# A change to a kernel

A Trainium2 kernel in raw Bass. Each change is traced through the code before it is run; then its result is given, and at the end why.

## The inputs

From the reference program:

~~~python
D_MODEL = 1024
BATCH = 1
SEQ = 512
DEPTH = 2
HEAD_DIM = 64
GROUP_HEADS = 4
GROUP_WIDTH = GROUP_HEADS * HEAD_DIM
N_MIXERS = 4
MIX_WIDTH = N_MIXERS * GROUP_WIDTH
DIFF_HALF = HEAD_DIM // 2
MLSTM_CHUNK = 64
MLSTM_CONV = 4
HGRN_KEY = 64
HGRN_CHUNK = 16
NSA_KV_DIM = HEAD_DIM
CMP_LEN = 32
CMP_STRIDE = 16
SEL_BLOCK = 64
SEL_TOPK = 16
WINDOW = 512
Q_BLOCK = 128
N_GROUPS = 4
EXPERTS_PER_GROUP = 8
TOPK_IN_GROUP = 2
D_EXPERT = 256
EPS = 1e-6
NEG_INF = -1e30
LB_FLOOR = 1e-30
F32 = jnp.float32
IN_WIDTHS = (
    GROUP_WIDTH, GROUP_WIDTH, GROUP_WIDTH,
    GROUP_WIDTH, GROUP_WIDTH, GROUP_WIDTH, GROUP_HEADS, GROUP_HEADS, GROUP_WIDTH,
    GROUP_HEADS * HGRN_KEY, GROUP_HEADS * HGRN_KEY, GROUP_WIDTH, GROUP_WIDTH,
    GROUP_WIDTH, 6 * NSA_KV_DIM, 3 * GROUP_HEADS,
)
IN_COLS = sum(IN_WIDTHS)
kernel_name = "hymba_style_diffattn_mlstm_hgrn2_nsa_hmoe"
~~~

The reference program's inputs, by name, type and shape:

~~~text
x: float32 [1, 512, 1024]
norm_mix: float32 [2, 1024]
norm_ffn: float32 [2, 1024]
w_in: float32 [2, 1024, 3476]
w_out: float32 [2, 1024, 1024]
diff_q_gain: float32 [2, 32]
diff_k_gain: float32 [2, 32]
diff_lambda: float32 [2, 4, 32]
diff_sub_gain: float32 [2, 4, 64]
mlstm_conv: float32 [2, 4, 512]
mlstm_gate_bias: float32 [2, 2, 4]
mlstm_out_gain: float32 [2, 4, 64]
hgrn_lower_bounds: float32 [2, 256]
hgrn_out_gain: float32 [2, 4, 64]
nsa_cmp_pos: float32 [2, 2, 32, 64]
nsa_cmp_w1: float32 [2, 2, 2048, 64]
nsa_cmp_w2: float32 [2, 2, 64, 64]
nsa_q_gain: float32 [2, 64]
nsa_k_gain: float32 [2, 3, 64]
nsa_out_gain: float32 [2, 4, 64]
moe_w_group: float32 [2, 1024, 4]
moe_b_group: float32 [2, 4]
moe_w_expert: float32 [2, 1024, 32]
moe_b_expert: float32 [2, 32]
moe_w_gate: float32 [2, 4, 8, 1024, 256]
moe_w_up: float32 [2, 4, 8, 1024, 256]
moe_w_down: float32 [2, 4, 8, 256, 1024]
~~~

## The kernel

This version passes the check below. Parts that the changes do not touch are left out, as marked.

~~~python
import math
from contextlib import ExitStack
import numpy as np
import concourse.bass as bass
from concourse import mybir
F32 = mybir.dt.float32
I32 = mybir.dt.int32
ALU = mybir.AluOpType
ACT = mybir.ActivationFunctionType
AX = mybir.AxisListType
LAYERS, SEQ, DIM = 2, 512, 1024
P = 128
NC = SEQ // P
KD = DIM // P
HEADS, HD = 4, 64
GW = HEADS * HD
HALF = HD // 2
IN_COLS = 3476
EPS = 1e-6
NEG = -1e30
CMP_LEN, CMP_STRIDE = 32, 16
NCMP = (SEQ - CMP_LEN) // CMP_STRIDE + 1
EXPERTS, GROUPS, PER_GROUP, FF = 32, 4, 8, 256
HB = 32
NB = SEQ // HB
LEVELS = 5
LN_SPLIT = 2.0 ** 50
AQ, AK, AV, BV, BI, BF, BO, CI, CG, DQ, KS, VS, KW, VW, DG, PW = (
    0, 256, 512, 768, 1024, 1028, 1032, 1288, 1544, 1800, 2056, 2120, 2184, 2248, 2312, 2324)
W_IN = [(0, 512), (2824, 384), (3208, 268), (512, 256), (768, 512), (1800, 512), (1280, 260), (1540, 260),
        (2312, 512)]
PROJ = [
# ... lines 33 to 42 left out
LOADS = len(W_IN) + 2
R_DQ, R_DK, R_NQ, R_NK, R_OG, R_BG, R_BE, R_LAM, RW = 0, 32, 64, 128, 320, 1344, 1348, 1380, 1508
C_NM, C_NF, C_CONV, C_POS, C_LB, C_GB, CW = 0, 8, 16, 32, 64, 68, 70
K_ID, K_LVL, K_CAUS, K_CMPB, K_CMPV, K_SEG, K_IOTA = (
    0, 128, 896, 1024, 1520, 1644, 2156)
K_SLOT, K_BLK, K_THR, K_UP, K_FOLD, K_T2, K_T4, K_HALF, K_OOB, K_MASK, K_WAIT, KW_ALL = (
    2164, 2292, 2344, 2352, 2480, 2544, 2552, 2560, 2561, 2562, 2568, 2620)
MAPS = []
# ... lines 51 to 53 left out
NSA_Q = (0, 1, 4, 5)
# ... lines 55 to 57 left out
ITERS = [(2 * h + m, c) for h in range(HEADS) for c in range(NC) for m in range(2)]
PAIRED = len(ITERS)
ITERS += [(m, c) for m in range(2 * HEADS, 4 * HEADS) for c in range(NC)]
UNITS = [(i, i + 1) for i in range(0, PAIRED, 2)] + [(i,) for i in range(PAIRED, len(ITERS))]
UNIT_OF = {i: n for n, u in enumerate(UNITS) for i in u}
QK_COPIES = [[(("h", 4 * j + i), i) for i in range(4)] for j in range(2)] + \
# ... lines 64 to 66 left out
ST = 1624
SLOTS = 64
BLOCKS = 48
TABW = BLOCKS + 4
OUTSIDE = 8192
PEEL = 32
RING = 6
WOFF = [0, 512, 896, 1152]
ROOTS = 5
def attention_order():
    out = []
    for k in range(-1, len(UNITS) + 2):
        if k + 1 < len(UNITS):
            out += [("S", i) for i in UNITS[k + 1]]
        if 0 <= k - 1 < len(UNITS):
            out.append(("T", k - 1))
        if 0 <= k - 2:
            out.append(("O", k - 2))
        if k in (2, 4):
            out += [(("cp", "co")[k // 4], c) for c in range(NC)]
    return out
def psum_plan():
    at, n = {}, 0
    def add(key):
        nonlocal n
        at[key] = n
        n += 1
# ... lines 94 to 148 left out
class Steps:
    def __init__(self, eng, own):
        self.eng, self.own, self.n = eng, own, {}
    def count(self, ins, sem):
        ins.then_inc(sem, 1)
        self.n[id(sem)] = self.n.get(id(sem), 0) + 1
        return self.n[id(sem)]
    def then(self, ins, sem=None):
        sem = self.own if sem is None else sem
        self.eng.wait_ge(sem, self.count(ins, sem))
def build(nc, d, out):
    ctx = ExitStack()
    with ctx:
        def sb(name, shape, dt=F32):
            return ctx.enter_context(nc.sbuf_tensor(name, shape, dt))
        def sem(name):
            return ctx.enter_context(nc.semaphore(name))
        X = sb("X", [P, NC, DIM])
        K = sb("K", [P, KW_ALL])
        R = sb("R", [P, RW])
        C = sb("C", [P, CW])
        M = sb("area", [P, 43104])
        st = sb("stats", [P, ST])
        def area(a, shape):
            n = int(np.prod(shape))
            v = M[:, a:a + n]
            if len(shape) == 2:
                v = v.rearrange("p (a b) -> p a b", a=shape[0])
            if len(shape) == 3:
                v = v.rearrange("p (a b c) -> p a b c", a=shape[0], b=shape[1])
            return v
# ... lines 180 to 184 left out
        QKT = area(25680, [8, SEQ])
# ... lines 186 to 197 left out
        WT = area(25680, [2, 1280])
        D = area(28240, [2, SEQ])
        E = area(35932, [2, SEQ])
# ... lines 201 to 207 left out
        A = area(31836, [HEADS, SEQ])
        St = area(21584, [2, 16, P])
        ysq = area(35932, [NC, 3 * GW])
        hsq = area(25680, [NC, GW])
        wgu = [area(a, [2, KD, FF]) for a in (0, 6144, 25680, 31824, 39008, 17488)]
        wdn = [area(a, [2, DIM]) for a in (4096, 10240, 29776, 35920, 13392, 15440)]
        h2n = area(17488, [NC, DIM])
        waste = area(21584, [NC, DIM])
        gi = area(12288, [TABW]).bitcast(I32)
        si = area(12340, [TABW]).bitcast(I32)
        ebt = area(12392, [TABW])[0:1, :].bitcast(I32)
        sil = area(12444, [2, P])
        actT = area(12700, [2, P])
        rt = area(12956, [NC, 36])
        wr = area(13100, [KD, 36])
        rtmp = area(37968, [16 * EXPERTS])
        hots = area(38480, [NC, 2 * EXPERTS])
        hots8 = area(38480, [2 * NC, EXPERTS])
        rk = area(38736, [NC + 1, EXPERTS])
        nblk = area(38896, [EXPERTS])
        bend = area(38928, [EXPERTS])
        bst = area(38960, [EXPERTS])
        hg = area(21584, [2, 512])
        hgT = area(22608, [2, 4, P])
        au = area(23632, [2, 512])
        ysb = area(24656, [2, 512])
        oslot = area(22608, [2 * NC, P])
        oblk = area(23632, [2 * NC, 3, TABW])
        selsum = area(24880, [NC, EXPERTS])
        tab = area(25008, [3, TABW])
        yc = area(25680, [NC, 2 * DIM])
        ident = K[:, K_ID:K_ID + P]
        caus = K[:, K_CAUS:K_CAUS + P]
        index = sb("index", [P, 2, 2], I32)
        psum = [ctx.enter_context(nc.psum_tensor(f"bank{i}", [P, 512], F32)) for i in range(8)]
        at = psum_plan()
        at_st = [0]
        def small(*shape):
            n = int(np.prod(shape))
            v = st[:, at_st[0]:at_st[0] + n]
            at_st[0] += n
            if len(shape) == 2:
                v = v.rearrange("p (a b) -> p a b", a=shape[0])
            if len(shape) == 3:
                v = v.rearrange("p (a b c) -> p a b c", a=shape[0], b=shape[1])
            return v
        Hd, posb, Kc, KcT, Vc = small(2, NCMP), small(2), small(2, HD), small(NCMP), small(HD)
        nmax, psumcol, fac = small(len(ITERS)), small(len(ITERS)), small(len(ITERS))
# ... lines 256 to 261 left out
        dec = small(2, NB)
        nopcell, tmp = small(1), sb("scratch", [P, 2 * HD])
        rbest, rsecond, rmark, gprob, rx1 = (small(NC) for _ in range(5))
        ghot, rx0 = small(NC, GROUPS), small(NC, GROUPS)
# ... lines 266 to 270 left out
        which = small(2 * NC)
        wait = small(TABW)[0:1, :].bitcast(I32)
        oblk8 = small(2 * NC, EXPERTS)
        assert at_st[0] <= ST
        names = """h2_ready h2_out sel_ready ob_ready route_ready x_new const_in par_in w1_in bias_in wr_in out_done
            act_own dve_own ss mean root h_ready qkn_ready ck_n cs_x cs_e cs_p mixed gsig exp_done
            lam_d lam_e conv_m silu_m gate_a gate_b gate_r en_d vm_ready md me w_ready
            lb_a lb_b hsig hF hln hx he hqk hst hq_in sq ysq y_ready rt_x rt_e""".split()
        s = {n: sem(n) for n in names}
        full = [sem(f"bank_full{i}") for i in range(8)]
        free = [sem(f"bank_free{i}") for i in range(8)]
        x_in = [sem(f"x_in{c}") for c in range(NC)]
        yc_in = [sem(f"yc_in{c}") for c in range(NC)]
        w_in_sem = [sem(f"w_in{i}") for i in range(2)]
        moe = [{n: sem(f"{n}_{l}") for n in """tr_full tr_copied au_full au_copied fold_full silu_done act_ready
            y_full y_copied gather0 gather1 scatter0 scatter1 gather_index scatter_index""".split()
                + [f"{n}{i}" for n in ("gu_in", "dn_in") for i in range(RING)]}
               for l in range(LAYERS)]
        h_rows = nc.dram_tensor("h_rows", (2 * SEQ, 512), F32, kind="Internal").ap()
        y_rows = nc.dram_tensor("y_rows", (4 * SEQ, 512), F32, kind="Internal").ap()
        def take(eng, key):
            n = at[key]
            if n >= 8:
                eng.wait_ge(free[n % 8], n // 8)
            return psum[n % 8]
        def filled(ins, key):
            ins.then_inc(full[at[key] % 8], 1)
        def ready(eng, key):
            n = at[key]
            eng.wait_ge(full[n % 8], n // 8 + 1)
            return psum[n % 8]
        def release(ins, key):
            ins.then_inc(free[at[key] % 8], 1)
        def copied(eng, key):
            n = at[key]
            eng.wait_ge(free[n % 8], n // 8 + 1)
        def x_ready(eng, l, c=NC - 1):
            if l:
                eng.wait_ge(s["x_new"], NC * (l - 1) + c + 1)
            else:
                eng.wait_ge(x_in[c], 16)
        def pairs(eng, l):
            eng.wait_ge(s["route_ready"], l + 1)
            return eng.value_load(ebt[0:1, BLOCKS:BLOCKS + 1], min_val=1, max_val=(BLOCKS - PEEL) // 2)
        def gathered(e, u):
            return 16 * (e // 2 + 1) if isinstance(e, int) else e * 8 + (16 - 8 * u)
        def slot(e, u):
            return e % RING if isinstance(e, int) else PEEL % RING + u
        def blocks(eng, more, step):
            for e in range(PEEL):
                step(e, e % 2, e // RING + 1)
            with eng.Fori(0, more) as turn:
                for u in range(2):
                    step(turn * 2 + (PEEL + u), u, turn + (PEEL // RING + 1))
        def scratch(l):
            j = (l * LOADS + len(W_IN) - 1) % 2
            return probs[j], negSs[j]
        def qk_tile(where):
            return (hT if where[0] == "h" else QKT)[:, where[1], :]
        PTILES = []
# ... lines 331 to 334 left out
        def ptile(l, g, kind, what, c):
            return (l, "pn", g, c) if kind == "n" else (l, "pt", what)
        LAST_OF = {g: ptile(0, *[(t[0], t[1], t[4], t[5]) for t in PTILES if t[0] == g][-1])[1:]
                   for g in range(len(PROJ))}
        def projected(eng, l, groups):
            for g in groups:
                for t in [t for t in PTILES if t[0] == g][-4:]:
                    copied(eng, ptile(l, g, t[1], t[4], t[5]))
        block = ctx.enter_context(nc.Block())
        @block.sync
        def _(sp):
            for c in range(NC):
                sp.dma_start(X[:, c, :], d["x"][P * c:P * (c + 1), :]).then_inc(x_in[c], 16)
            sp.dma_start(K[:, :], d["constants"]).then_inc(s["const_in"], 16)
            def load_in(l, n):
                j = l * LOADS + n
# ... lines 351 to 359 left out
                        ready(sp, (l, "O", len(UNITS) - 1))
                    src = d["w_out"][l, :, a:a + w].rearrange("(k p) n -> p k n", p=P)
                sp.dma_start(wring[:, j % 2, :, 0:w], src).then_inc(w_in_sem[j % 2], 16)
            def gate_up(l, e, u, x, emptied):
                m = moe[l]
                if emptied is not None:
                    sp.wait_ge(m["au_full"], emptied)
                i = slot(e, u)
                for j, name in enumerate(("moe_w_gate", "moe_w_up")):
                    sp.dma_start(wgu[i][:, j],
                                 d[name][l, x].rearrange("e (p k) f -> p (e k) f", p=P)).then_inc(m[f"gu_in{i}"], 16)
            def down(l, e, u, x, emptied):
                m = moe[l]
                if emptied is not None:
                    sp.wait_ge(m["y_full"], emptied)
                i = slot(e, u)
                sp.dma_start(wdn[i][:, :, :], d["moe_w_down"][l, x].rearrange("e (k p) f -> p (e k) f", p=P)) \
                    .then_inc(m[f"dn_in{i}"], 16)
            def fixed(e):
                return slice(e, e + 1)
            def load_first(l):
                for k in range(KD):
                    ready(sp, (l, "yt", k))
                for e in range(4):
                    gate_up(l, e, e % 2, fixed(e), None)
                    down(l, e, e % 2, fixed(e), None)
            def load_second(l):
                down(l, 4, 0, fixed(4), None)
                down(l, 5, 1, fixed(5), None)
                ready(sp, (l, "rt"))
                gate_up(l, 4, 0, fixed(4), None)
                sp.wait_ge(s["h2_out"], 16 * (l + 1))
                gate_up(l, 5, 1, fixed(5), None)
            def load_experts(l):
# ... lines 394 to 400 left out
                with sp.Fori(0, more) as turn:
                    for u in range(2):
                        e = turn * 2 + (PEEL + u)
                        x = bass.ds(sp.value_load(ebt[0:1, bass.ds(e, 1)], min_val=0, max_val=EXPERTS - 1), 1)
                        emptied = sp.value_load(wait[0:1, bass.ds(e, 1)], min_val=PEEL - RING + 1, max_val=BLOCKS)
                        gate_up(l, e, u, x, emptied)
                        down(l, e, u, x, emptied)
                sp.wait_ge(m["y_full"], PEEL - 2)
                if l + 1 < LAYERS:
                    for i in range(2):
                        load_in(l + 1, i)
                for u in range(2):
                    sp.wait_ge(m[f"scatter{u}"], more * 16 + 8 * PEEL)
                for c in range(NC):
                    sp.dma_start(yc[:, c, :], y_rows[4 * P * c:4 * P * (c + 1), :]
# ... lines 416 to 448 left out
        def _(pe):
            def to_channels(l, name, src):
                for k in range(KD):
                    t = take(pe, (l, name, k))
                    for c in range(NC):
                        last = pe.transpose(t[:, c * P:(c + 1) * P], src[:, c, k * P:(k + 1) * P], ident)
                    filled(last, (l, name, k))
            def loaded(j):
                pe.wait_ge(w_in_sem[j % 2], 16 * (j // 2 + 1))
# ... lines 458 to 489 left out
            def compress_out(l):
                for j in range(2):
                    t = take(pe, (l, "cc", j))
                    copied(pe, (l, "ch", j))
                    filled(pe.matmul(t[0:NCMP, 0:HD], Hd[0:HD, j, :], w2[0:HD, j, :], start=True, stop=True),
                           (l, "cc", j))
            def compress_keys(l):
                t = take(pe, (l, "ck"))
                pe.wait_ge(s["ck_n"], l + 1)
                filled(pe.transpose(t[:, 0:NCMP], Kc[0:NCMP, :, :].rearrange("p a b -> p (a b)"),
                                    ident[0:NCMP, 0:NCMP]), (l, "ck"))
            def compressed_scores(l):
                copied(pe, (l, "ck"))
                for o in range(2):
                    t = take(pe, (l, "cs", o))
                    for c in range(NC):
                        for i in range(2):
                            n = (2 * c + i) * NCMP
                            last = pe.matmul(t[:, n:n + NCMP], QKT[:, NSA_Q[2 * i + o], c * P:(c + 1) * P],
                                             KcT[:, :], start=True, stop=True)
                    filled(last, (l, "cs", o))
# ... lines 511 to 545 left out
            def gate_rows(l):
                for name, a in (("gi", BI), ("gf", BF)):
                    t = take(pe, (l, name))
                    for c in range(NC):
                        last = pe.transpose(t[0:HEADS, c * P:(c + 1) * P], Pn[:, c, a:a + HEADS], ident)
                    filled(last, (l, name))
            def gate_columns(l):
                t = take(pe, (l, "gc"))
                pe.wait_ge(s["gate_r"], l + 1)
                for n, row in enumerate((gA, gMt)):
                    for c in range(NC):
                        last = pe.transpose(t[:, 16 * n + HEADS * c:16 * n + HEADS * c + HEADS],
                                            row[:, c * P:(c + 1) * P], ident[0:HEADS, 0:HEADS])
                filled(last, (l, "gc"))
# ... lines 560 to 623 left out
            def route(l):
# ... lines 625 to 638 left out
                for i in range(2 * NC):
                    last = pe.matmul(t[:, 0:3 * TABW], oslot[:, i, :],
                                     oblk[:, i, :, :].rearrange("p a b -> p (a b)"),
                                     start=(i == 0), stop=(i == 2 * NC - 1))
                filled(last, (l, "rb"))
            def experts(l):
                m = moe[l]
                more = pairs(pe, l)
                for i in range(8):
                    last = max(v for v in at.values() if v % 8 == i and v <= at[(l, "rb")])
                    pe.wait_ge(free[i], last // 8 + 1)
                def turn_tokens(e, u):
                    pe.wait_ge(m[f"gather{u}"], gathered(e, u))
                    if not isinstance(e, int) or e >= 2:
                        pe.wait_ge(m["tr_copied"], e - 1)
                    for k in range(4):
                        last = pe.transpose(psum[u][:, k * P:(k + 1) * P], hg[:, u, k * P:(k + 1) * P], ident)
                    last.then_inc(m["tr_full"], 1)
                def down(e, u, n):
                    static = isinstance(e, int)
                    pe.wait_ge(m["act_ready"], e + 1)
                    i = slot(e, u)
                    pe.wait_ge(m[f"dn_in{i}"], n * 16)
                    if not static or e >= 2:
                        pe.wait_ge(m["y_copied"], e - 1)
                    for k in range(2):
                        for j in range(2):
                            last = pe.matmul(psum[6 + u][SLOTS * j:SLOTS * (j + 1), :],
                                             actT[:, u, SLOTS * k:SLOTS * (k + 1)],
                                             wdn[i][:, k, 512 * j:512 * (j + 1)], start=(k == 0), stop=(k == 1),
                                             tile_position=(0, SLOTS * j))
                    last.then_inc(m["y_full"], 1)
                def step(e, u, n):
                    static = isinstance(e, int)
                    pe.wait_ge(m["tr_copied"], e + 1)
                    i = slot(e, u)
                    pe.wait_ge(m[f"gu_in{i}"], n * 32)
                    if not static or e >= 2:
                        pe.wait_ge(m["au_copied"], e - 1)
                    for k in range(4):
                        for j in range(2):
                            last = pe.matmul(psum[2 + u][SLOTS * j:SLOTS * (j + 1), :],
                                             hgT[:, u, k, SLOTS * j:SLOTS * (j + 1)], wgu[i][:, :, 4 * j + k, :],
                                             start=(k == 0), stop=(k == 3), tile_position=(0, SLOTS * j))
                    last.then_inc(m["au_full"], 1)
                    turn_tokens(e + 1, 1 - u)
                    if static and e >= 1:
                        down(e - 1, 1 - u, (e - 1) // RING + 1)
                    if not static and u:
                        down(e - 1, 0, n)
                    pe.wait_ge(m["au_copied"], e + 1)
                    if not static or e >= 2:
                        pe.wait_ge(m["act_ready"], e - 1)
                    for k in range(4):
                        last = pe.matmul(psum[4 + u][:, SLOTS * k:SLOTS * (k + 1)], au[:, u, k * P:(k + 1) * P],
                                         K[:, K_FOLD:K_FOLD + SLOTS], start=True, stop=True)
                    last.then_inc(m["fold_full"], 1)
                    if e == PEEL - 1 if static else u:
                        down(e, u, n)
                turn_tokens(0, 0)
                blocks(pe, more, step)
                pe.wait_ge(m["gather1"], more * 16 + (8 * PEEL + 16))
                pe.wait_ge(m["gather_index"], more * 2 + (PEEL + 3))
            pe.wait_ge(s["const_in"], 16)
            for l in range(LAYERS):
                pe.wait_ge(s["h_ready"], l + 1)
                to_channels(l, "ht", tok)
                for k in range(KD):
                    copied(pe, (l, "ht", k))
                project(l, (0, 1, 2, 3, 4))
# ... lines 709 to 718 left out
                to_channels(l, "qk", tok)
                for k in range(KD):
                    copied(pe, (l, "qk", k))
                compressed_scores(l)
# ... lines 723 to 735 left out
                for c in range(NC):
                    for j in range(2):
                        w = wring[:, (l * LOADS + len(W_IN) + j) % 2]
                        t = take(pe, (l, "wo", c, j))
                        for k in range(KD):
                            last = pe.matmul(t[:, :], hT[:, k, c * P:(c + 1) * P], w[:, k, :],
                                             start=(k == 0), stop=(k == KD - 1))
                        filled(last, (l, "wo", c, j))
                pe.wait_ge(s["h2_ready"], l + 1)
                to_channels(l, "h2", h2n)
                for k in range(KD):
                    copied(pe, (l, "h2", k))
                pe.wait_ge(s["wr_in"], 32 * (l + 1))
                t = take(pe, (l, "rt"))
                for c in range(NC):
                    for k in range(KD):
                        last = pe.matmul(t[:, 36 * c:36 * c + 36], hT[:, k, c * P:(c + 1) * P], wr[:, k, :],
                                         start=(k == 0), stop=(k == KD - 1))
                filled(last, (l, "rt"))
                route(l)
                experts(l)
        @block.gpsimd
        def _(pool):
            last_h_row, last_y_row = pool.to_reg(2 * SEQ - 1), pool.to_reg(4 * SEQ - 1)
            for l in range(LAYERS):
                m = moe[l]
                more = pairs(pool, l)
                pool.wait_ge(s["h2_out"], 16 * (l + 1))
                def next_column(table, i, e, u, done, filled):
                    if not isinstance(e, int) or e >= 1:
                        pool.wait_ge(m[f"{done}{1 - u}"], gathered(e - 1, 1 - u))
                    pool.wait_ge(m[filled], e + 1)
                    pool.tensor_copy(index[:, i, 1 - u:2 - u], table[:, bass.ds(e + 1, 1)]).then_inc(m[filled], 1)
                def gather(e, u):
                    if not isinstance(e, int) or e >= 2:
                        pool.wait_ge(m["tr_full"], e - 1)
                    next_column(gi, 0, e, u, "gather", "gather_index")
                    pool.indirect_dma_start(
                        out=hg[:, u, :], out_offset=None, in_=h_rows,
                        in_offset=bass.IndirectOffsetOnAxis(ap=index[:, 0, u:u + 1], axis=0),
                        bounds_check=last_h_row, oob_is_err=False).then_inc(m[f"gather{u}"], 16)
                def scatter(e, u):
                    pool.wait_ge(m["y_copied"], e + 1)
                    next_column(si, 1, e, u, "scatter", "scatter_index")
                    pool.indirect_dma_start(
                        out=y_rows, out_offset=bass.IndirectOffsetOnAxis(ap=index[:, 1, u:u + 1], axis=0),
                        in_=ysb[:, u, :], in_offset=None,
                        bounds_check=last_y_row, oob_is_err=False).then_inc(m[f"scatter{u}"], 16)
                def step(e, u, _):
                    gather(e + 2, u)
                    if not isinstance(e, int) or e >= 2:
                        scatter(e - 2, u)
                for i, table in enumerate((gi, si)):
                    pool.tensor_copy(index[:, i, 0:1], table[:, 0:1]) \
                        .then_inc(m[("gather_index", "scatter_index")[i]], 1)
                for e in range(2):
                    gather(e, e)
                blocks(pool, more, step)
                for u in range(2):
                    scatter(more * 2 + (PEEL - 2 + u), u)
        @block.scalar
        def _(act):
            sc = Steps(act, s["act_own"])
            def squares(l, first):
                for c in range(NC):
                    if first:
                        x_ready(act, l, c)
                    else:
                        for j in range(2):
                            copied(act, (l, "wo", c, j))
                    act.activation((tok if first else waste)[:, c, :], X[:, c, :], ACT.Square,
                                   accum_out=ms[:, c:c + 1]).then_inc(s["ss"], 1)
            def root(l, u, a):
                act.wait_ge(s["mean"], ROOTS * l + u + 1)
                act.activation(a, a, ACT.Sqrt).then_inc(s["root"], 1)
            def evens(l, name, col):
                for k in range(0, KD, 2):
                    t = ready(act, (l, name, k))
                    if name == "qk":
                        for where, mask in QK_COPIES[k]:
                            scale = 1.0 if mask is None else K[:, K_MASK + mask:K_MASK + mask + 1]
                            ins = act.activation(qk_tile(where), t[:, :], ACT.Copy, scale=scale)
                    elif col is None:
                        ins = act.activation(hT[:, k, :], t[:, :], ACT.Copy)
                    else:
                        ins = act.activation(hT[:, k, :], t[:, :], ACT.Copy, scale=C[:, col + k:col + k + 1])
                    release(ins, (l, name, k))
            def copies(l, groups):
                for g, kind, a, n, what, c, vector in PTILES:
# ... lines 825 to 828 left out
                    if kind == "n":
                        ins = act.activation(Pn[:, c, what:what + n], t[:, 0:n], ACT.Copy)
                    elif what[0] == "m":
                        ins = act.activation(mraw[:, int(what[1]), 3:], t[:, :], ACT.Copy)
                    else:
                        ins = act.activation(hqf[:, int(what[1]), :], t[:, :], ACT.Copy)
                    release(ins, key)
            def gates(l, a, n):
                act.activation(Pn[:, :, a:a + n], Pn[:, :, a:a + n], ACT.Sigmoid).then_inc(s["gsig"], 1)
            def experts(l):
                m = moe[l]
                more = pairs(act, l)
                def outputs(e, u):
                    act.wait_ge(m["y_full"], e + 1)
                    if not isinstance(e, int) or e >= 2:
                        act.wait_ge(m[f"scatter{u}"], gathered(e - 2, u))
                    act.activation(ysb[:, u, :], psum[6 + u][:, :], ACT.Copy).then_inc(m["y_copied"], 1)
                def step(e, u, _):
                    static = isinstance(e, int)
                    act.wait_ge(m["au_full"], e + 1)
                    if not static or e >= 2:
                        act.wait_ge(m["fold_full"], e - 1)
                    act.activation(au[:, u, :], psum[2 + u][:, :], ACT.Copy).then_inc(m["au_copied"], 1)
                    if e >= 1 if static else u:
                        outputs(e - 1, 1 - u)
                    act.wait_ge(m["fold_full"], e + 1)
                    if not static or e >= 2:
                        act.wait_ge(m["act_ready"], e - 1)
                    act.activation(sil[:, u, :], psum[4 + u][:, 0:P], ACT.Silu).then_inc(m["silu_done"], 1)
                    if e == PEEL - 1 if static else u:
                        outputs(e, u)
                blocks(act, more, step)
            act.wait_ge(s["const_in"], 16)
            for l in range(LAYERS):
                squares(l, True)
                root(l, 0, ms[:, 0:NC])
                act.wait_ge(s["par_in"], 32 * (l + 1))
# ... lines 866 to 873 left out
                for j in range(2):
                    t = ready(act, (l, "ch", j))
                    sc.then(act.activation(posb[0:HD, j:j + 1], t[0:HD, NCMP:NCMP + 1], ACT.Copy))
                    release(act.activation(Hd[0:HD, j, :], t[0:HD, 0:NCMP], ACT.Gelu_apprx_tanh,
                                           bias=posb[0:HD, j:j + 1]), (l, "ch", j))
# ... lines 879 to 886 left out
                act.wait_ge(s["conv_m"], l + 1)
                act.activation(mqk[:, :, :], mqk[:, :, :], ACT.Silu).then_inc(s["silu_m"], 1)
                projected(act, l, (5,))
                hq = hqf[:, 0:2, :]
                act.activation(hq, hq, ACT.Silu).then_inc(s["hsig"], 1)
                copies(l, (8,))
                evens(l, "qk", None)
# ... lines 894 to 954 left out
        def _(dve):
            sv = Steps(dve, s["dve_own"])
            then = sv.then
            def inv_root(l, u, a):
                dve.wait_ge(s["root"], ROOTS * l + u + 1)
                then(dve.reciprocal(rs[:a.shape[0], 0:a.shape[1]], a))
            def normalise(l, u, dst, sig):
                dve.wait_ge(s["ss"], NC * (2 * l + (u == 4) + 1))
                dve.tensor_scalar(ms[:, 0:NC], ms[:, 0:NC], 1.0 / DIM, EPS, ALU.mult, ALU.add).then_inc(s["mean"], 1)
                inv_root(l, u, ms[:, 0:NC])
                for c in range(NC):
                    x = X[:, c, :]
                    if u == 4:
                        x = x.rearrange("p (q k) -> p k q", k=KD)
                    ins = dve.tensor_scalar(dst[:, c, :] if u == 0 else dst[:, c, :].rearrange("p (k q) -> p k q", k=KD),
                                            x, rs[:, c:c + 1], None, ALU.mult)
                ins.then_inc(sig, 1)
            def odds(l, name, col):
                for k in range(1, KD, 2):
# ... lines 974 to 1004 left out
            def mul(o, a, c):
                return dve.tensor_tensor(o, a, c, ALU.mult)
# ... lines 1007 to 1040 left out
            def differential_lambda(l):
                v = R[:, R_LAM:R_LAM + 4 * HALF].rearrange("p (a b w) -> p a b w", a=2, b=2)
                then(mul(tmp[:, 0:2 * HALF].rearrange("p (a w) -> p a w", a=2), v[:, :, 0, :], v[:, :, 1, :]))
                dve.tensor_reduce(lam4, tmp[:, 0:2 * HALF].rearrange("p (a w) -> p a w", a=2), AX.X, ALU.add) \
                    .then_inc(s["lam_d"], 1)
                dve.wait_ge(s["lam_e"], l + 1)
                then(dve.tensor_tensor(lam, lam4[:, 1:2], lam4[:, 0:1], ALU.subtract))
                then(dve.tensor_scalar(lam, lam, -(0.8 - 0.6 * math.exp(-0.3 * l)), None, ALU.add))
# ... lines 1049 to 1063 left out
            def compress_keys(l):
                t = ready(dve, (l, "ck"))
                release(dve.tensor_copy(KcT[:, :], t[:, 0:NCMP]), (l, "ck"))
            def compressed_scores(l):
                bc = K[:, K_CMPB:K_CMPB + 16 * NCMP].rearrange("p (a n) -> p a n", n=NCMP)
                for o in range(2):
                    t = ready(dve, (l, "cs", o))
                    release(dve.tensor_tensor(Sc[:, o::2, :], t[:, 0:8 * NCMP].rearrange("p (a n) -> p a n", n=NCMP),
                                              bc[:, o::2, :], ALU.add), (l, "cs", o))
                for o in range(2):
                    copied(dve, (l, "cs", o))
                then(dve.tensor_reduce(cmx[:, :], Sc[:, :, :], AX.X, ALU.max))
                dve.tensor_tensor(Sc[:, :, :], Sc[:, :, :],
                                  cmx.rearrange("p (a o) -> p a o", o=1).to_broadcast([P, 16, NCMP]),
                                  ALU.subtract).then_inc(s["cs_x"], 1)
            def compressed_probabilities(l):
                dve.wait_ge(s["cs_e"], l + 1)
                dve.wait_ge(s["gsig"], 3 * (l + 1))
                then(dve.tensor_reduce(cfac[:, :], Sc[:, :, :], AX.X, ALU.add))
                then(dve.reciprocal(cfac[:, :], cfac[:, :]))
                f = cfac.rearrange("p (c h) -> p c h", c=NC)
                then(mul(f, f, Pn[:, :, DG:DG + 12:3]))
                S4 = Sc[:, :, :].rearrange("p (c h) n -> p c h n", c=NC)
                V4 = K[:, K_CMPV:K_CMPV + NC * NCMP].rearrange("p (c o n) -> p c o n", c=NC, o=1)
                then(mul(S4, S4, V4.to_broadcast([P, NC, HEADS, NCMP])))
                mul(Sc[:, :, :], Sc[:, :, :], cfac.rearrange("p (a o) -> p a o", o=1).to_broadcast([P, 16, NCMP])) \
                    .then_inc(s["cs_p"], 1)
            def compressed_turned(l):
                for c in range(NC):
                    t = ready(dve, (l, "cp", c))
                    release(dve.tensor_copy(PcT[0:NCMP, HEADS * c:HEADS * (c + 1), :],
                                            t[0:NCMP, :].rearrange("p (h q) -> p h q", h=HEADS)), (l, "cp", c))
            def compressed_outputs(l):
                for c in range(NC):
                    t = ready(dve, (l, "co", c))
                    release(dve.tensor_copy(tok[:, c, 768:1024], t[:, 0:GW]), (l, "co", c))
# ... lines 1100 to 1102 left out
                def negated(i):
                    m, c = ITERS[i]
                    n = (c + 1) * P
                    t = ready(dve, (l, "S", i))
                    if i >= 4:
                        dve.wait_ge(s["exp_done"], len(ITERS) * l + i - 3)
                    release(dve.tensor_tensor_reduce(
                        out=negS[:, i % 4, 0:n], in0=t[:, 0:n], in1=bias[:, MAPS[m][3], SEQ - n:SEQ],
                        scale=-1.0, scalar=3e38, op0=ALU.add, op1=ALU.min, accum_out=nmax[:, i:i + 1]),
                        (l, "S", i))
                def mix(i):
                    n = (ITERS[i][1] + 1) * P
                    dve.wait_ge(s["exp_done"], len(ITERS) * l + i + 2)
                    f = fac[:, i + 1:i + 2]
                    then(dve.reciprocal(f, psumcol[:, i + 1:i + 2]))
                    then(dve.scalar_tensor_tensor(f, f, lam, psumcol[:, i:i + 1], ALU.mult, ALU.mult))
                    dve.scalar_tensor_tensor(prob[:, i % 4, 0:n], prob[:, (i + 1) % 4, 0:n], f, prob[:, i % 4, 0:n],
                                             ALU.mult, ALU.add).then_inc(s["mixed"], 1)
                def outputs(u):
                    i = UNITS[u][0]
                    m, c = ITERS[i]
                    t = ready(dve, (l, "O", u))
                    head = MAPS[m][4]
                    dst = tok[:, c, head * HD:head * HD + HD]
                    f = fac[:, i:i + 1]
                    then(dve.reciprocal(f, psumcol[:, i:i + 1]))
                    if i < PAIRED:
                        release(dve.tensor_scalar(dst, t[:, 0:HD], f, None, ALU.mult), (l, "O", u))
                        return
                    g = DG + 3 * (head - 12) + 1 + m % 2
                    then(mul(f, f, Pn[:, c, g:g + 1]))
                    copied(dve, (l, "O", u - NC) if m % 2 else (l, "co", c))
                    release(dve.scalar_tensor_tensor(dst, t[:, 0:HD], f, dst, ALU.mult, ALU.add), (l, "O", u))
# ... lines 1136 to 1179 left out
            def gate_columns(l):
                t = ready(dve, (l, "gc"))
                release(dve.tensor_copy(gcol[:, :, :, :].rearrange("p a c h -> p (a c h)"), t[:, 0:32]), (l, "gc"))
# ... lines 1183 to 1191 left out
                    def weights(c):
                        n = SEQ - c * P
                        i = NC * h + c
                        dve.wait_ge(s["me"], NC * HEADS * l + i + 1)
                        t = ready(dve, (l, "ms", h, c))
                        w = WT[:, h % 2, WOFF[c]:WOFF[c] + n]
                        release(dve.scalar_tensor_tensor(w, t[:, 0:n], HD ** -0.5, E[:, c % 2, 0:n],
                                                         ALU.mult, ALU.mult), (l, "ms", h, c))
                        copied(dve, (l, "ms", h, c))
                        mul(w[:, 0:P], w[:, 0:P], caus).then_inc(s["w_ready"], 1)
# ... lines 1202 to 1265 left out
                def products(lev):
                    mask = K[:, K_LVL + lev * P:K_LVL + (lev + 1) * P].bitcast(I32) \
                        .rearrange("p (o t) -> p o t", o=1).to_broadcast([P, NC, P])
                    for h in range(HEADS):
                        t = ready(dve, (l, "ha", lev, h))
                        release(dve.copy_predicated(A[:, h, :].rearrange("p (c t) -> p c t", c=NC), mask,
                                                    t[:, :].rearrange("p (c t) -> p c t", c=NC)), (l, "ha", lev, h))
# ... lines 1273 to 1319 left out
            def squares_mean(sq, cols, first, heads):
                return dve.tensor_reduce(ms[:, 0:64].rearrange("p (c h) -> p c h", c=NC)[:, :, first:first + heads],
                                         sq[:, :, cols:cols + heads * HD].rearrange("p c (h w) -> p c h w", w=HD),
                                         AX.X, ALU.add)
            def output_squares(l):
                copied(dve, (l, "mo", HEADS - 1))
                copied(dve, (l, "O", len(UNITS) - 1))
                mul(ysq[:, :, 0:2 * GW], tok[:, :, 0:2 * GW], tok[:, :, 0:2 * GW])
                then(mul(ysq[:, :, 2 * GW:], tok[:, :, 3 * GW:], tok[:, :, 3 * GW:]))
            def sum_squares():
                squares_mean(ysq, 0, 0, 8)
                squares_mean(ysq, 2 * GW, 12, HEADS)
            def output_gain(l, part):
                def gain(a):
                    return R[:, R_OG + a:R_OG + a + GW].rearrange("p (o n) -> p o n", o=1).to_broadcast([P, NC, GW])
                dve.wait_ge(s["gsig"], 3 * (l + 1))
                v, by = ((Pn[:, :, BO:BO + GW], gain(GW)), (tok[:, :, GW:2 * GW], Pn[:, :, BO:BO + GW]),
                         (Pn[:, :, CG:CG + GW], gain(2 * GW)), (tok[:, :, 0:GW], gain(0)),
                         (tok[:, :, 3 * GW:], gain(3 * GW)))[part]
                then(mul(v, v, by))
# ... lines 1340 to 1353 left out
            def route(l):
# ... lines 1355 to 1360 left out
                def col(v, n):
                    return v.rearrange("p (c o) -> p c o", o=1).to_broadcast([P, NC, n])
                def first_best(v, n, best, hot):
                    then(dve.tensor_reduce(best, v, AX.X, ALU.max))
                    then(dve.tensor_tensor(hot, v, col(best, n), ALU.is_equal))
                    then(mul(hot, hot, desc[:, :, PER_GROUP - n:].to_broadcast([P, NC, n])))
                    then(dve.tensor_reduce(rmark, hot, AX.X, ALU.max))
                    then(dve.tensor_tensor(hot, hot, col(rmark, n), ALU.is_equal))
# ... lines 1369 to 1400 left out
                def up(v, n):
                    return v.rearrange("p (a o) -> p a o", o=1).to_broadcast([v.shape[0], v.shape[1], n])
# ... lines 1403 to 1451 left out
                then(last)
                dve.tensor_copy(gi, tab[:, 0, :])
                dve.tensor_copy(si, tab[:, 1, :]).then_inc(s["route_ready"], 1)
            def experts(l):
                m = moe[l]
                more = pairs(dve, l)
                gain = C[:, C_NF:C_NF + KD].rearrange("p (j k o) -> p k j o", j=2, o=1) \
                    .to_broadcast([P, 4, 2, SLOTS])
                def tokens(e, u):
                    static = isinstance(e, int)
                    dve.wait_ge(m["tr_full"], e + 1)
                    if not static or e >= 2:
                        dve.wait_ge(m["au_full"], e - 1)
                    mul(hgT[:, u].rearrange("p k (j n) -> p k j n", j=2),
                        psum[u][:, :].rearrange("p (k j n) -> p k j n", k=4, j=2), gain) \
                        .then_inc(m["tr_copied"], 1)
                def step(e, u, _):
                    tokens(e + 1, 1 - u)
                    dve.wait_ge(m["silu_done"], e + 1)
                    if not isinstance(e, int) or e >= 2:
                        dve.wait_ge(m["y_full"], e - 1)
                    mul(actT[:, u, :], sil[:, u, :], psum[4 + u][:, P:2 * P]).then_inc(m["act_ready"], 1)
                tokens(0, 0)
                blocks(dve, more, step)
                dve.wait_ge(m["scatter_index"], more * 2 + (PEEL + 1))
                for c in range(NC):
                    dve.wait_ge(yc_in[c], 16 * (l + 1))
                    for j, w in enumerate((gprob, rx[1])):
                        ins = dve.scalar_tensor_tensor(X[:, c, :], yc[:, c, DIM * j:DIM * (j + 1)], w[:, c:c + 1],
                                                       X[:, c, :], ALU.mult, ALU.add)
                        if j == 0:
                            then(ins)
                    ins.then_inc(s["x_new"], 1)
            dve.wait_ge(s["const_in"], 16)
            for l in range(LAYERS):
                for c in range(NC):
# ... lines 1488 to 1520 left out
_NAMED = ["x", "w_in", "w_out", "nsa_cmp_w1", "nsa_cmp_w2", "moe_w_group", "moe_w_expert",
# ... lines 1522 to 1574 left out
def kernel(**inputs):
# ... lines 1576 to 1585 left out
    d = {n: nc.dram_tensor(n, a.shape, mybir.dt.from_np(a.dtype), kind="ExternalInput").ap()
         for n, a in arrays.items()}
    out = nc.dram_tensor("out", (SEQ, DIM), F32, kind="ExternalOutput").ap()
# ... lines 1589 to 1592 left out
~~~

## The check

Each version is built for the chip and then run in the instruction-level simulator with its race detector on. The run must end, and the outputs must be finite and agree with the reference within bounds. A version can fail by a data race, a semaphore race, a deadlock, NaN or inf, wrong values, a read of memory that it has not written, or a refusal by the build. The simulator fills memory that was never written with NaN and refuses most reads of bytes that still belong to an earlier tile.

## Change 1, to the kernel above

~~~diff
--- before.py
+++ after.py
@@ -216,7 +216,6 @@
         gi = area(12288, [TABW]).bitcast(I32)
         si = area(12340, [TABW]).bitcast(I32)
         ebt = area(12392, [TABW])[0:1, :].bitcast(I32)
-        sil = area(12444, [2, P])
         actT = area(12700, [2, P])
         rt = area(12956, [NC, 36])
         wr = area(13100, [KD, 36])
@@ -229,7 +228,8 @@
         bst = area(38960, [EXPERTS])
         hg = area(21584, [2, 512])
         hgT = area(22608, [2, 4, P])
-        au = area(23632, [2, 512])
+        sil = area(23632, [2, 2 * P])[0:SLOTS]
+        act_rows = area(24144, [2, 2 * P])[0:SLOTS]
         ysb = area(24656, [2, 512])
         oslot = area(22608, [2 * NC, P])
         oblk = area(23632, [2 * NC, 3, TABW])
@@ -238,7 +238,7 @@
         yc = area(25680, [NC, 2 * DIM])
         ident = K[:, K_ID:K_ID + P]
         caus = K[:, K_CAUS:K_CAUS + P]
-        index = sb("index", [P, 2, 2], I32)
+        index = sb("index", [P, 2, 3], I32)
         psum = [ctx.enter_context(nc.psum_tensor(f"bank{i}", [P, 512], F32)) for i in range(8)]
         at = psum_plan()
         at_st = [0]
@@ -282,7 +282,7 @@
         x_in = [sem(f"x_in{c}") for c in range(NC)]
         yc_in = [sem(f"yc_in{c}") for c in range(NC)]
         w_in_sem = [sem(f"w_in{i}") for i in range(2)]
-        moe = [{n: sem(f"{n}_{l}") for n in """tr_full tr_copied au_full au_copied fold_full silu_done act_ready
+        moe = [{n: sem(f"{n}_{l}") for n in """tr_full tr_copied gu_full silu_done act_ready turned_full actT_ready
             y_full y_copied gather0 gather1 scatter0 scatter1 gather_index scatter_index""".split()
                 + [f"{n}{i}" for n in ("gu_in", "dn_in") for i in range(RING)]}
                for l in range(LAYERS)]
@@ -363,7 +363,7 @@
             def gate_up(l, e, u, x, emptied):
                 m = moe[l]
                 if emptied is not None:
-                    sp.wait_ge(m["au_full"], emptied)
+                    sp.wait_ge(m["gu_full"], emptied)
                 i = slot(e, u)
                 for j, name in enumerate(("moe_w_gate", "moe_w_up")):
                     sp.dma_start(wgu[i][:, j],
@@ -656,7 +656,7 @@
                     last.then_inc(m["tr_full"], 1)
                 def down(e, u, n):
                     static = isinstance(e, int)
-                    pe.wait_ge(m["act_ready"], e + 1)
+                    pe.wait_ge(m["actT_ready"], e + 1)
                     i = slot(e, u)
                     pe.wait_ge(m[f"dn_in{i}"], n * 16)
                     if not static or e >= 2:
@@ -674,31 +674,32 @@
                     i = slot(e, u)
                     pe.wait_ge(m[f"gu_in{i}"], n * 32)
                     if not static or e >= 2:
-                        pe.wait_ge(m["au_copied"], e - 1)
-                    for k in range(4):
+                        pe.wait_ge(m["act_ready"], e - 1)
+                    for k in range(KD):
                         for j in range(2):
-                            last = pe.matmul(psum[2 + u][SLOTS * j:SLOTS * (j + 1), :],
-                                             hgT[:, u, k, SLOTS * j:SLOTS * (j + 1)], wgu[i][:, :, 4 * j + k, :],
-                                             start=(k == 0), stop=(k == 3), tile_position=(0, SLOTS * j))
-                    last.then_inc(m["au_full"], 1)
+                            last = pe.matmul(psum[2 + u][SLOTS * j:SLOTS * (j + 1), 0:FF],
+                                             hgT[:, u, k % 4, SLOTS * (k // 4):SLOTS * (k // 4 + 1)],
+                                             wgu[i][:, j, k, :],
+                                             start=(k == 0), stop=(k == KD - 1), tile_position=(0, SLOTS * j))
+                    last.then_inc(m["gu_full"], 1)
                     turn_tokens(e + 1, 1 - u)
                     if static and e >= 1:
                         down(e - 1, 1 - u, (e - 1) // RING + 1)
                     if not static and u:
                         down(e - 1, 0, n)
-                    pe.wait_ge(m["au_copied"], e + 1)
+                    pe.wait_ge(s["const_in"], 16)
+                    pe.wait_ge(m["act_ready"], e + 1)
                     if not static or e >= 2:
-                        pe.wait_ge(m["act_ready"], e - 1)
-                    for k in range(4):
-                        last = pe.matmul(psum[4 + u][:, SLOTS * k:SLOTS * (k + 1)], au[:, u, k * P:(k + 1) * P],
-                                         K[:, K_FOLD:K_FOLD + SLOTS], start=True, stop=True)
-                    last.then_inc(m["fold_full"], 1)
+                        pe.wait_ge(m["actT_ready"], e - 1)
+                    for k in range(2):
+                        last = pe.transpose(psum[4 + u][:, SLOTS * k:SLOTS * (k + 1)],
+                                            act_rows[:, u, P * k:P * (k + 1)], ident[0:SLOTS, 0:SLOTS])
+                    last.then_inc(m["turned_full"], 1)
                     if e == PEEL - 1 if static else u:
                         down(e, u, n)
                 turn_tokens(0, 0)
                 blocks(pe, more, step)
                 pe.wait_ge(m["gather1"], more * 16 + (8 * PEEL + 16))
-                pe.wait_ge(m["gather_index"], more * 2 + (PEEL + 3))
             pe.wait_ge(s["const_in"], 16)
             for l in range(LAYERS):
                 pe.wait_ge(s["h_ready"], l + 1)
@@ -761,33 +762,32 @@
                 m = moe[l]
                 more = pairs(pool, l)
                 pool.wait_ge(s["h2_out"], 16 * (l + 1))
-                def next_column(table, i, e, u, done, filled):
-                    if not isinstance(e, int) or e >= 1:
-                        pool.wait_ge(m[f"{done}{1 - u}"], gathered(e - 1, 1 - u))
-                    pool.wait_ge(m[filled], e + 1)
-                    pool.tensor_copy(index[:, i, 1 - u:2 - u], table[:, bass.ds(e + 1, 1)]).then_inc(m[filled], 1)
+                def column(table, i, e, u, sig, n):
+                    pool.tensor_copy(index[:, i, u:u + 1], table[:, bass.ds(e, 1)]).then_inc(m[sig], 1)
+                    pool.wait_ge(m[sig], n)
+                    pool.tensor_copy(index[:, i, 2:3], table[:, bass.ds(e + 1, 1)])
+                    return index[:, i, u:u + 1]
                 def gather(e, u):
-                    if not isinstance(e, int) or e >= 2:
+                    static = isinstance(e, int)
+                    if not static or e >= 2:
                         pool.wait_ge(m["tr_full"], e - 1)
-                    next_column(gi, 0, e, u, "gather", "gather_index")
+                    at_row = gi[:, e:e + 1] if static else column(gi, 0, e, u, "gather_index", e - (PEEL + 1))
                     pool.indirect_dma_start(
                         out=hg[:, u, :], out_offset=None, in_=h_rows,
-                        in_offset=bass.IndirectOffsetOnAxis(ap=index[:, 0, u:u + 1], axis=0),
+                        in_offset=bass.IndirectOffsetOnAxis(ap=at_row, axis=0),
                         bounds_check=last_h_row, oob_is_err=False).then_inc(m[f"gather{u}"], 16)
                 def scatter(e, u):
+                    static = isinstance(e, int)
                     pool.wait_ge(m["y_copied"], e + 1)
-                    next_column(si, 1, e, u, "scatter", "scatter_index")
+                    at_row = si[:, e:e + 1] if static else column(si, 1, e, u, "scatter_index", e - (PEEL - 3))
                     pool.indirect_dma_start(
-                        out=y_rows, out_offset=bass.IndirectOffsetOnAxis(ap=index[:, 1, u:u + 1], axis=0),
+                        out=y_rows, out_offset=bass.IndirectOffsetOnAxis(ap=at_row, axis=0),
                         in_=ysb[:, u, :], in_offset=None,
                         bounds_check=last_y_row, oob_is_err=False).then_inc(m[f"scatter{u}"], 16)
                 def step(e, u, _):
                     gather(e + 2, u)
                     if not isinstance(e, int) or e >= 2:
                         scatter(e - 2, u)
-                for i, table in enumerate((gi, si)):
-                    pool.tensor_copy(index[:, i, 0:1], table[:, 0:1]) \
-                        .then_inc(m[("gather_index", "scatter_index")[i]], 1)
                 for e in range(2):
                     gather(e, e)
                 blocks(pool, more, step)
@@ -845,16 +845,12 @@
                     act.activation(ysb[:, u, :], psum[6 + u][:, :], ACT.Copy).then_inc(m["y_copied"], 1)
                 def step(e, u, _):
                     static = isinstance(e, int)
-                    act.wait_ge(m["au_full"], e + 1)
+                    act.wait_ge(m["gu_full"], e + 1)
                     if not static or e >= 2:
-                        act.wait_ge(m["fold_full"], e - 1)
-                    act.activation(au[:, u, :], psum[2 + u][:, :], ACT.Copy).then_inc(m["au_copied"], 1)
+                        act.wait_ge(m["act_ready"], e - 1)
+                    act.activation(sil[:, u, :], psum[2 + u][0:SLOTS, 0:FF], ACT.Silu).then_inc(m["silu_done"], 1)
                     if e >= 1 if static else u:
                         outputs(e - 1, 1 - u)
-                    act.wait_ge(m["fold_full"], e + 1)
-                    if not static or e >= 2:
-                        act.wait_ge(m["act_ready"], e - 1)
-                    act.activation(sil[:, u, :], psum[4 + u][:, 0:P], ACT.Silu).then_inc(m["silu_done"], 1)
                     if e == PEEL - 1 if static else u:
                         outputs(e, u)
                 blocks(act, more, step)
@@ -1461,7 +1457,7 @@
                     static = isinstance(e, int)
                     dve.wait_ge(m["tr_full"], e + 1)
                     if not static or e >= 2:
-                        dve.wait_ge(m["au_full"], e - 1)
+                        dve.wait_ge(m["gu_full"], e - 1)
                     mul(hgT[:, u].rearrange("p k (j n) -> p k j n", j=2),
                         psum[u][:, :].rearrange("p (k j n) -> p k j n", k=4, j=2), gain) \
                         .then_inc(m["tr_copied"], 1)
@@ -1469,11 +1465,14 @@
                     tokens(e + 1, 1 - u)
                     dve.wait_ge(m["silu_done"], e + 1)
                     if not isinstance(e, int) or e >= 2:
+                        dve.wait_ge(m["turned_full"], e - 1)
+                    mul(act_rows[:, u, :], sil[:, u, :], psum[2 + u][SLOTS:P, 0:FF]).then_inc(m["act_ready"], 1)
+                    dve.wait_ge(m["turned_full"], e + 1)
+                    if not isinstance(e, int) or e >= 2:
                         dve.wait_ge(m["y_full"], e - 1)
-                    mul(actT[:, u, :], sil[:, u, :], psum[4 + u][:, P:2 * P]).then_inc(m["act_ready"], 1)
+                    dve.tensor_copy(actT[:, u, :], psum[4 + u][:, 0:P]).then_inc(m["actT_ready"], 1)
                 tokens(0, 0)
                 blocks(dve, more, step)
-                dve.wait_ge(m["scatter_index"], more * 2 + (PEEL + 1))
                 for c in range(NC):
                     dve.wait_ge(yc_in[c], 16 * (l + 1))
                     for j, w in enumerate((gprob, rx[1])):
~~~

### Trace

1. The diff, hunk by hunk.
 - `sil` leaves 12444. The new `sil` is 23632..24144 and `act_rows` is 24144..24656, both on partitions 0..63. `au` goes.
 - `index` grows to [P,2,3].
 - Semaphores: `au_full`, `au_copied` and `fold_full` go; `gu_full`, `turned_full` and `actT_ready` come.
 - SP `gate_up`: waits on `gu_full`.
 - PE: gate goes to rows 0..63 and up to rows 64..127 of bank 2+u, columns 0:256. Two transposes replace the fold in bank 4+u. `down` waits on `actT_ready`. The closing `gather_index` wait goes.
 - Pool: static blocks use `gi`/`si` columns as DMA offsets. Dynamic blocks copy a column, wait, make a second copy into column 2, then issue the DMA.
 - ACT: Silu straight from bank 2+u.
 - DVE: multiply into `act_rows`, then copy bank 4+u into `actT`. The closing `scatter_index` wait goes.

2. Space. `hgT` is 22608+1024 = 23632, `sil` ends at 24144, and `act_rows` ends at 24656, where `ysb` starts. `oblk` covers 23632..24880, but PE reads it in the `rb` matmuls before its expert matmuls. ACT writes `sil` only after `gu_full`, so those reads are over. `selsum` and `tab` meet only `ysb`, as the old layout did.

3. Are the products the same? `hgT[:, u, k, 64j:]` holds half j, channel group 4j+k. The old weight index was `4 * j + k`; the new loop has k in 0..7, reading `k % 4` and half `k // 4` with `wgu[i][:, j, k, :]`. For k=5 that is half 1, group 1, weight group 5, which agrees. Output [64,256] has K=128 and M=64. The fold is replaced by accumulating eight k.

4. Two groups are open in one bank: j=0 in quadrants 0-1 and j=1 in quadrants 2-3. The Trainium skill's PSUM page says groups in different quadrants are independent, since `first_mm` clears only the quadrants written. Each j starts at k=0 and stops at k=7. No partial sum is lost.

5. Operands. Silu takes [64,256] from PSUM to [64,256] in SBUF. The multiply has in0 in SBUF from partition 0 and in1 in PSUM from partition 64. Is that pair barred? The Trainium skill's VectorE page compares start partitions among SBUF inputs, and its hang also needs two SBUF inputs. Here only one is SBUF and one PSUM, within the one-PSUM-input rule.

6. The transposes take `act_rows[:, u, P*k:P*(k+1)]`, [64,128], with `ident[0:64,0:64]`, giving [128,64] at columns 64k. `actT[:, u, 64k:]` then has f = 128k+p on its partitions, and `wdn` is loaded by `e (k p) f`. The contraction indices agree.

7. Semaphores on PE, ACT and DVE, e=0. PE writes bank 2 (`gu_full`=1) and turns block 1. ACT writes `sil` (1). DVE finishes `tokens(1)`, multiplies (`act_ready`=1), and waits `turned_full`>=1. PE, having `act_ready`>=1, transposes; DVE copies, `actT_ready`=1. At e=1 PE runs `down(0)` on that value before waiting `act_ready`>=2. ACT `outputs(0)` follows `y_full`=1.

8. Reuse at e=2. Bank 2 is rewritten after `act_ready`>=1, so DVE's multiply of block 0 is over, and that followed ACT's read. `sil[0]` also waits `act_ready`>=1. `act_rows[0]` waits `turned_full`>=1, bank 4 waits `actT_ready`>=1, `actT[0]` waits `y_full`>=1, and `hgT[0]` waits `gu_full`>=1. ACT and DVE reads of bank 2 for one block are split by `silu_done`.

9. Could the dynamic part deadlock? At e=31 PE runs `down(30)`, then `down(31)`. At e=32 (u=0) it does neither. At e=33 it runs `down(32)` in the middle, then `down(33)`. DVE at e=32 needs `y_full`>=31, already 32; at e=33 it needs 32. ACT at e=33 runs Silu before `outputs(32)` and `outputs(33)`. For `down(33)` DVE needs only `turned_full`>=34, incremented just before. The next turn starts clean, and the last turn needs no extra event.

10. Pool counts. Static gathers are 0..33; the first dynamic is e=34, waiting 34-33 = 1. Static scatters are 0..29; the first dynamic is 30, waiting 30-29 = 1. With `more`=8, gather reaches e=49 and the second copy reads column 50, below 52. Scatter reaches 47 and reads 48.

11. Index reuse. Gather e waits `tr_full`>=e-1, so gather e-2 has landed before `index[:, 0, u]` changes. Scatter e waits `y_copied`>=e+1; ACT's copy e itself waited for scatter e-2. Each first copy is waited before the DMA, which also covers the eight Q7 cores. Static offsets come from `gi`/`si`, complete at `route_ready`.

12. Column 2 is never read. Are successive writes to it ordered? Each core serves its own partitions and takes instructions in turn. The next waited column copy also completes only when every core finishes, so earlier second copies are over by then.

13. The last second copy of layer 0 reads `si` on Pool with no increment, and the next layer's `dve.tensor_copy(si, tab[:, 1, :])` overwrites it. The removed `scatter_index` wait used to cover the copy in this place. What remains is the scatter DMA behind it, `scatter1`, SP's y load and `yc_in`. Pool's queue is FIFO, but the Trainium skill says consecutive Pool instructions are no barrier between cores and that a core pair generates the descriptors. So in strict terms a lagging core's read is not signalled. Whether the detector carries Pool's order through the DMA is not settled by the printed lines. The overwrite lies a whole layer later.

14. The removed `gather_index` wait. The last gather's second copy is followed by scatter column copies that Pool waits on, and their DMAs reach DVE through `yc_in`. That read is ordered. The last increments of both index semaphores are now waited on by Pool itself.

15. `load_experts`, `psum_plan` and `route` are partly left out; nothing is assumed of them.

16. Weighing. Arithmetic, counts, bank reuse and the loop all close. The riskiest access is the last unsignalled `pool.tensor_copy(index[:, i, 2:3], ...)`. It is closed only by the scatter DMA queued behind it and `dve.wait_ge(yc_in[c], 16 * (l + 1))`, and a strict detector could report a race there. A pass is forecast with limited confidence.

Verdict before the run: it passes the check (chance of passing: 60 in 100).

### Result

The version failed with a data race.

~~~text
RaceCondition: Single-core race (core 0)
WRITE(area) without proper synchronization with prior op READ(area) which is Pool instruction #85, but this WRITE is only synchronized with Pool instructions through #84.
Prior Instruction I-7094 :  PL TensorCopy out=[dt.int32@index_set+5:[[6, 128], [1, 1]]] in=[dt.int32@area_set:R[Pool_tmp_7099][[43104, 128], [1, 1]]] 
Current Instruction I-8231 : ACT Activation wait:S[bank_full7]>=47 out=[dt.float32@area_set+12356:[[43104, 128], [1, 512]]] in=[dt.float32@bank7_set:[[512, 128], [1, 512]], 0, 1, 0] func=ActivationFunctionType.Copy  update:S[bank_free7]++1
  F
~~~

## Trying a fix

Step 13 found it: Pool #85, writing `index_set+5` (i=1, column 2), is the unsignalled second copy reading `si`. The ACT write from `area+12356` overlaps `si` (12340..12392) but is ordered only through #84. Deleting that copy, whose column nothing reads, removes this read and its `gi` twin.

~~~diff
--- before.py
+++ after.py
@@ -766,5 +766,4 @@
                     pool.tensor_copy(index[:, i, u:u + 1], table[:, bass.ds(e, 1)]).then_inc(m[sig], 1)
                     pool.wait_ge(m[sig], n)
-                    pool.tensor_copy(index[:, i, 2:3], table[:, bass.ds(e + 1, 1)])
                     return index[:, i, u:u + 1]
                 def gather(e, u):
~~~

Every remaining column copy increments its index semaphore and Pool waits for it before issuing the DMA, whose completion leads through the y load to `yc_in` and `x_new`. No count changes, because the deleted copy carried no increment. Column 2 of `index` stays unused. The remaining risk is a second race in layer 1 that this one hid, for instance on the table columns which the static DMAs now read directly; those DMAs are covered by the final scatter counts. Chance of passing: 88 in 100.

The patched version passed the check.

The run confirms that deleting the copy clears the reported race and uncovers no other; the patched version was not run on a chip. It cures the fault and adds no wait. It gives up only the copy into column 2, which no printed line reads. That column is now idle, so `index` could return to `[P, 2, 2]`. The `gi` copy went in the same edit, so no run tested it alone. One sentence of the try is loosely worded: only a scatter DMA's completion is waited for directly before the y load. A `gi` column copy is covered because Pool waits for its increment and issues the last scatter DMA after that wait.

## Why change 1 failed

The rule is that a read is ordered before another engine's write only by a completion that covers the read itself. The message applies it: a DMA queued later on Pool did not vouch for a copy without an increment.

In the original kernel every index copy incremented its index semaphore, and `dve.wait_ge(m["scatter_index"], more * 2 + (PEEL + 1))`, the full count, stood before `x_new`.

The code suggests only the checker objects: nothing reads column 2, so a wrong value there reaches no result (not run).

The trace in hindsight. Step 13 reached the right copy and said its read is "not signalled", then left the matter open, and step 16 called it "closed only by the scatter DMA queued behind it" and `yc_in`. That was assumed, not shown. Step 13 itself noted that consecutive Pool instructions are no barrier between cores, which should have kept the finding open.

Its second error is the writer. It considered only `dve.tensor_copy(si, tab[:, 1, :])` and concluded that the "overwrite lies a whole layer later". `si` is a slice of the shared `M`, so any engine's next-layer write into those columns counts.

Comparing the removed `scatter_index` wait with the remaining increments would have shown that the second copies' reads of `si` are uncounted, the last of them with no counted copy behind it. Step 14's reasoning for the last `gi` copy fits the message, since counted scatter copies follow it. Step 10's counts recompute correctly. Step 12's finding that column 2 is never read already pointed to the patched version, which drops the copy.

To carry over. When a change removes a closing wait on a Pool counter and adds a Pool copy without an increment, find for the last such copy a completion that covers it, such as its own or that of a later Pool copy that is waited for, and follow the waits from there to the next write of the bytes it reads. Pool may do the first wait itself, as it does for the `gi` copies. The semaphore of a DMA queued behind the copy did not count as such a completion here, even though the copied value was never used.
